# A change to a kernel

A Trainium2 kernel in raw Bass. Each change is traced through the code before it is run; then its result is given, and at the end why.

## The inputs

From the reference program:

~~~python
D_MODEL = 1024
BATCH = 1
SEQ = 256
DEPTH = 2
CTX_LEN = 256
GRID_W = 64
N_MIXERS = 4
Q_BLOCK = 128
ROPE_THETA = 10000.0
NORM_EPS = 1e-6
N_MOD = 9
D_FF = 2816
NEG_INF = -1e30
DA_QK_DIM = 64
DA_HEADS = D_MODEL // (2 * DA_QK_DIM)
DA_V_DIM = 2 * DA_QK_DIM
DA_QKV = 2 * DA_HEADS * 2 * DA_QK_DIM + DA_HEADS * DA_V_DIM
GA_HEAD_DIM = 128
GA_HEADS = D_MODEL // GA_HEAD_DIM
GA_KV_HEADS = 2
MLA_HEADS = 16
MLA_Q_RANK = 256
MLA_KV_RANK = 128
MLA_NOPE_DIM = 64
MLA_ROPE_DIM = 32
MLA_V_DIM = 64
SWA_HEAD_DIM = 64
SWA_HEADS = D_MODEL // SWA_HEAD_DIM
SWA_KV_HEADS = 2
WINDOW = 128
BAND = Q_BLOCK + 2 * WINDOW
DEPTH_2 = 1
HEAD_DIM = 64
DSA_GROUPS = ((128, 1), (512, 4), (2048, 16))
DSA_HEADS_PER_GROUP = 4
DSA_HEADS = DSA_HEADS_PER_GROUP * len(DSA_GROUPS)
MOBA_HEADS = 8
MOBA_BLOCK = 256
MOBA_TOPK = 3
MOBA_Q_CHUNK = 64
D_FF_2 = ((8 * D_MODEL // 3 + 127) // 128) * 128
DSA_WIDTH = DSA_HEADS * HEAD_DIM
MOBA_WIDTH = MOBA_HEADS * HEAD_DIM
EPS = 1e-6
NEG = -1e30
def setup_inputs(seed=0):
    out = dict(first_inputs(seed))
    for name, value in second_inputs(seed + 1).items():
        if name != "x":
            out[name + "_2"] = value
    return out
def setup_inputs(seed=0):
    import zlib
    import numpy as np
    out = dict(_drawn_inputs(seed))
    spreads = {}
    factors = {'da_subln': 4.321,
     'ga_q_norm': 8.0,
     'ga_k_norm': 8.0,
     'norm_ffn1_2': 8.0,
     'norm_mix_2': 8.0,
     'norm_ffn2_2': 23.447,
     'norm_final_2': 8.123}
    for name, (base, spread) in spreads.items():
        noise = np.random.default_rng([zlib.crc32(name.encode()), seed]).standard_normal(out[name].shape)
        drawn = base * np.exp(spread * noise) if base else spread * noise
        out[name] = __import__('jax').numpy.asarray(drawn.astype(out[name].dtype))
    for name, factor in factors.items():
        out[name] = (out[name] * factor).astype(out[name].dtype)
    return out
~~~

## The kernel

This version passes the check below. Parts that the changes do not touch are left out, as marked.

~~~python
import numpy as np
import concourse.bass as bass
import concourse.mybir as mybir
D = 1024
CH = D // 128
CTX, SEQ = 256, 256
TOK = CTX + SEQ
FULL, LAT = slice(0, TOK), slice(CTX, TOK)
DFF = 2816
FCH = DFF // 128
EPS = 1e-6
MASKED = -1e30
GRID_W = 64
THETA = 10000.0
RING = 6
AHEAD = 4
TW = 1024
DA_HEADS, DA_QK = 8, 64
GA_HEADS, GA_KV, GA_DIM = 8, 2, 128
DSA_GROUPS = ((128, 1), (512, 4), (2048, 16))
DSA_HPG = 4
MOBA_HEADS, HEAD64 = 8, 64
LAMBDA_INIT = 0.2
MODS = 9 * CH
ADA_SLOTS = 4
ADA_FIRST = 2 * CH
ADA_FREE = 4
ADA_OUT = (3, 3, 3, 3, 2, 2)
COL = {}
# ... lines 30 to 34 left out
NCOL = _at
TAB = {"ident": 0, "rot": 128, "da_cos": 256, "da_sin": 512, "ga_cos": 768, "ga_sin": 1024}
NTAB = 1280
DIST = {("dsa", 0): 0, ("dsa", 1): 384, ("moba", 0): 1152, ("moba", 1): 1280}
NDIST = 1536
def halves(tok):
    return [LAT, slice(0, CTX)] if tok == FULL else [LAT]
# ... lines 42 to 45 left out
    ada, at = {}, ADA_FIRST
# ... lines 47 to 53 left out
    out, t, f, norms, sums, gated, pieces = [], 0, 0, 0, 0, 0, 0
    for n, (kind, tok_in, tok_out, layer, part) in enumerate(spec):
# ... lines 56 to 77 left out
def out_pieces(kind, tok):
    if tok == LAT:
        return [(j, LAT, {"ffn": 4 + j % 2, "b2": j % 2, "ga": (0, 1, 4, 5)[j % 4]}[kind]) for j in range(CH)]
    first, banks = (6, (4, 5, 0, 1)) if kind == "ffn" else (2, (4, 5, 0, 1))
    tail = [(j, half) for half in halves(FULL) for j in range(first, CH)]
    return [(j, FULL, 4 + j % 2 if kind == "ffn" else j) for j in range(first)] \
        + [(j, half, banks[i % 4]) for i, (j, half) in enumerate(tail)]
def out_parts(kind):
    return [(0, 8), (8, 15), (15, 22)] if kind == "ffn" else [(0, 8)]
FILL_UNITS = 3
FILL_KEPT = {"da": 4, "ga": 2, "b2": 0}
def mixer_plan(kind, t0):
    sets, t, idx, U = [], t0, 0, 0
    def item(what, s, g, tok, **more):
        nonlocal t, idx
        it = {"what": what, "s": s, "g": g, "tok": tok, "t": t, "idx": idx, "norm": False, "rope": False, **more}
        t, idx = t + 1, idx + 1
        return it
# ... lines 96 to 104 left out
        for h in range(GA_HEADS):
            g = h // (GA_HEADS // GA_KV)
            items = []
            if h % (GA_HEADS // GA_KV) == 0:
                kv = [item("k", h, 0, FULL, norm=True, rope=True, par=g % 2), item("v", h, 0, FULL, par=g % 2)]
                items += kv
            items.append(item("q", h, 0, LAT, norm=True, rope=True, par=0, place=h % 3))
            sets.append({"s": h, "items": items, "q": items[-1:], "k": kv[:1], "v": kv[1:],
                         "units": [{"qt": qt, "keys": TOK, "ocol": qt * 128} for qt in (2, 3)]})
    else:
        for s in range(6):
            ng = 3 if s < 2 else 1
            items = [item(w, s, g, LAT, par=s % 2) for g in range(ng) for w in "qkv"]
            sets.append({"s": s, "items": items, "q": items[0::3], "k": items[1::3], "v": items[2::3],
                         "units": [{"qt": qt, "j": j, "keys": 128 * (qt + 1), "ocol": (2 * j + qt) * 128}
                                   for j in (0, 1) for qt in (1, 0)]})
    for st in sets:
        st["first_unit"] = U
        for u in st["units"]:
            u.update(U=U, set=st, tiles=u["keys"] // 128)
            U += 1
        st["last_unit"] = U - 1
    order, turns, ropes, norms, clock, pending = [], 0, 0, 0, 0, []
    heads = done = 0
    def add(op, x):
        nonlocal turns, ropes, norms, heads
        entry = [op, x, None]
        if op in ("ss", "rot", "vtr", "T", "oss"):
            entry[2] = turns
            turns += 1
        if op == "rot":
            ropes += 1
            x["rope_n"] = ropes
        if op == "ss":
            norms += 1
            x["norm_n"] = norms
        if op in ("ss", "vtr", "oss"):
            x["turn"] = entry[2]
        if op == "oss":
            heads += 1
        order.append(entry)
    def add_T(u):
        u["blocks"] = [(g, kt) for g in range(len(u["set"]["v"])) for kt in range(u["tiles"])]
        u["turns"] = []
        for a in range(0, len(u["blocks"]), 4):
            u["turns"].append(turns)
            add("T", (u, a, min(a + 4, len(u["blocks"]))))
        u["turn"] = turns - 1
    def add_part(part):
        nonlocal clock
        add("proj", part)
        clock += 1
        it, _, k1 = part
        if k1 == CH:
            if it["norm"] or it["rope"] or it["what"] == "v":
                pending.append(("ss" if it["norm"] else "rot" if it["rope"] else "vtr", it, clock + 2))
    def prepare(n):
        op, it, _ = pending.pop(n)
        add(op, it)
        if op == "ss":
            pending.append(("rot", it, clock + 2))
    def prepare_due():
        for n, (_, _, due) in enumerate(pending):
            if due <= clock:
                prepare(n)
                return
    def prepare_all(of):
        while True:
            n = next((n for n, (_, it, _) in enumerate(pending) if any(it is o for o in of)), None)
            if n is None:
                return
            prepare(n)
    def parts(s):
        if s >= len(sets):
            return []
        return [(it, k, k + 2) for it in sets[s]["items"] if it["idx"] not in begun for k in range(0, CH, 2)]
# ... lines 181 to 195 left out
    units = [u for st in sets for u in st["units"]]
# ... lines 197 to 199 left out
        last = sets[-1]["s"]
        filler = [(d, k, min(k + 2, last), min(k + 2, last)) for k in range(0, last, 2) for d in range(2)]
    kept = FILL_KEPT[kind]
    def fill(count):
        nonlocal clock
        while count and len(filler) > kept and filler[0][3] <= done:
            add("early", filler.pop(0)[:3])
            clock += 1
            count -= 1
    LAG = 2
    for U in range(len(units) + LAG):
# ... lines 211 to 216 left out
            nxt, n, nu = parts(st["s"] + ahead), U - st["first_unit"], len(st["units"])
            mine = nxt[n * len(nxt) // nu:(n + 1) * len(nxt) // nu]
        fills = 1 if not mine and U >= len(units) - FILL_UNITS else 0
        third = -(-len(mine) // 3)
        if old:
            add_T(old)
        if 1 <= U <= len(units):
            add("C", units[U - 1])
        for part in mine[:third]:
            add_part(part)
        fill(fills)
        prepare_due()
        if u:
            if U == st["first_unit"]:
                prepare_all(st["q"] + st["k"])
            add("S", u)
        for part in mine[third:2 * third]:
            add_part(part)
        fill(fills)
        prepare_due()
        if old:
            if old["U"] == old["set"]["first_unit"]:
                prepare_all(old["set"]["v"])
            add("PV", old)
            if old["U"] == old["set"]["last_unit"]:
                if old["set"]["s"]:
                    prepare_all(sets[old["set"]["s"] - 1:old["set"]["s"]])
                add("O", old["set"])
                if kind == "da":
                    pending.append(("oss", old["set"], clock + 2))
                else:
# ... lines 248 to 260 left out
def build(nc, A):
    F32, F32R = mybir.dt.float32, mybir.dt.float32r
    ACT, ALU, AX = mybir.ActivationFunctionType, mybir.AluOpType, mybir.AxisListType
    BLOCKS, COLS = sub_blocks()
    N_TILES = len(COLS)
    END = {"n": len(BLOCKS), "np": BLOCKS[-1]["np"] + 1, "layer": None}
    EXP_SET, SILU_SET, SIG_SET = "natural_log_exp_and_others", "silu_and_others", "sigmoid_and_others"
# ... lines 268 to 273 left out
    def region(start):
        at = [start]
        def take(name, shape, dt=F32):
            t = nc.alloc_sbuf_tensor_at(name, [128, *shape], dt, offset=at[0])
            at[0] += (int(np.prod(shape)) * 4 + 31) // 32 * 32
            return t
        return take, at
# ... lines 281 to 306 left out
    take, at = region(GU0)
    q_st, k_st = take("q_st", [2, 768]), take("k_st", [2, 768])
# ... lines 309 to 319 left out
    take, at = region(MIX0)
# ... lines 321 to 331 left out
    take, at = region(MISC0)
# ... lines 333 to 346 left out
    psum = nc.alloc_psum_tensor("psum", [128, 8, 512], F32)
    PVB, SUMS, RSTD = 2, 6, 7
    ITEM_BANKS = (2, 3, 4, 5)
    PAIR_BANKS = (2, 4, 0)
    TURN = (3, 7)
# ... lines 352 to 365 left out
    shift_sum, shift_ready = sem("shift_sum"), sem("shift_ready")
    lam_sum, lam_exp, lam_ready, lam_step = sem("lam_sum"), sem("lam_exp"), sem("lam_ready"), sem("lam_step")
    h_ready, hsq_ready, hacc_ready, hss_ready = sem("h_ready"), sem("hsq_ready"), sem("hacc_ready"), sem("hss_ready")
    lat_done = sem("lat_done")
    ln_done, rstd_h_ready, rstd_y_ready = sem("ln_done"), sem("rstd_h_ready"), sem("rstd_y_ready")
    v1_ready, uhi_ready, ulo_ready = sem("v1_ready"), sem("uhi_ready"), sem("ulo_ready")
    gate_scaled, up_scaled = sem("gate_scaled"), sem("up_scaled")
    silu_ready, g_ready, ghi_ready, gu_ready = sem("silu_ready"), sem("g_ready"), sem("ghi_ready"), sem("gu_ready")
    y_evac, ysq_ready, yacc_ready, yss_ready = sem("y_evac"), sem("ysq_ready"), sem("yacc_ready"), sem("yss_ready")
    sqsum_zero, ymul_ready = sem("sqsum_zero"), sem("ymul_ready")
    out_ready, out_done = sem("out_ready"), sem("out_done")
    MS = {}
    for kind in ("da", "ga", "b2"):
        MS[kind] = {name: sem(f"{kind}_{name}") for name in (
            "proj_evac", "turn_ready", "turn_free0", "turn_free1", "rs_ready", "normed", "qk_ready", "s_ready", "biased",
            "max_part", "max_ready", "exp_done", "recip", "comb_part", "pc_ready", "pv_ready", "osq_ready",
            "o_evac", "on_ready", "ohi_ready", "olo_ready")}
    sig_ready, gate_part, gate_sum, mhi_ready, merged_ready = (sem("sig_ready"), sem("gate_part"), sem("gate_sum"),
                                                               sem("mhi_ready"), sem("merged_ready"))
    PAIR0, ADA0 = 2, 2
    def conds(b):
        if b["layer"] is None:
            return [(b["tok"], None)]
        both = [(slice(0, CTX), 2 * b["layer"] + 1), (LAT, 2 * b["layer"])]
        return [x for x in both if b["tok"] in (FULL, x[0])]
    def width(tok):
        return tok.stop - tok.start
    def ada_tile(phase, slot):
        if phase == "output":
            return ada_out[:, slot, :]
        return (ada_hi if slot < 2 else ada_lo)[:, slot % 2, :]
    def first_tile(n):
        return first_a[:, n, :] if n < 7 else first_b[:, n - 7, :]
    def u_count(b, p, c):
        return 2 * c + p + 1 if b["n"] == 0 else CH * (b["up"] + p) + c + 1
    def other(tok):
        return slice(0, CTX) if tok == LAT else LAT
    def v_count(b, p, c):
        return 2 * c + p + 1 if b["n"] == 0 else CH * (b["vp"] + p) + c + 1
    def plain_gain(b, c):
        g = COL["norm2"] + b["part"] * CH + c
        return col[:, g:g + 1]
    def shift_of(b, m, c):
        n = MODS * b["layer"] + 3 * b["part"] * CH + c
        return mcol[:, m % 2, n:n + 1]
    def sq_of(c, tok):
        return sq[:, c % 2, tok]
    def tail_of(b, half):
        return [i for i, (_, tok, _) in enumerate(b["pieces"]) if tok == half]
    def bank_before(b, i):
        return max((k for k in range(i) if b["pieces"][k][2] == b["pieces"][i][2]), default=None)
    def piece_end(b, i):
        j, tok, _ = b["pieces"][i]
        if b["split"] and tok == LAT:
            splits = [x for x in BLOCKS if x["split"] and x["n"] < b["n"]]
            return lat_done, sum(len(tail_of(x, LAT)) for x in splits) + tail_of(b, LAT).index(i) + 1
        parts = len(out_parts(b["kind"]))
        return tile_used, b["t_out"] + parts * (j + 1)
    LATE = {"ffn": {"m": 0, "v3": 1}, "da": {"r1": 0, "r4": 1, "m": 2, "v0": 3, "v2": 4, "v4": 5}}
    def late_piece(b, point):
        n = LATE[b["kind"]].get(point) if b["split"] else None
        return None if n is None else tail_of(b, halves(FULL)[1])[n]
    HEADS_AT = {"r3": 0, "r6": 1, "m": 2, "v0": 3, "v4": 4, "v7": 5}
    def pair_bank(m):
        return PAIR_BANKS[m % 3]
    def item_bank(it, n_first):
        return ITEM_BANKS[it["idx"]] if it["idx"] < n_first else it["idx"] % 2
    plans = {b["kind"]: mixer_plan(b["kind"], b["t_body"]) for b in BLOCKS if b["kind"] != "ffn"}
    def item_stage(it):
        n = width(it["tok"])
        off = it.get("place", it["g"]) * SEQ
        if it["what"] == "v":
            return vT[:, off:off + n]
        return (q_st if it["what"] == "q" else k_st)[:, it["par"], off:off + n]
    def latents(it):
        n = width(it["tok"])
        off = it.get("place", it["g"]) * SEQ + n - SEQ
        return (q_st if it["what"] == "q" else k_st)[:, it["par"], off:off + SEQ]
    def v_tile(it, kt):
        off = it["g"] * SEQ + kt * 128
        return v_st[:, it["par"], off:off + 128]
    def scores_of(kind, u):
        b0 = 4 + 2 * (u["U"] % 2)
        if kind == "da":
            return psum[:, 4:6, 0:u["keys"]]
        n = u["keys"] * len(u["set"]["v"])
        return psum[:, b0:b0 + 2, :].rearrange("p a b -> p (a b)")[:, 0:n]
    def pv_bank(kind, s):
        return 5 if kind == "ga" and s % 2 else PVB
    def turn_freed(S, turn):
        return S[f"turn_free{turn % 2}"], turn // 2 + 1
    def slope_col(kind, u, g):
        s = u["set"]["s"]
        n = DSA_HPG * g + 2 * s + u["j"] if s < 2 else len(DSA_GROUPS) * DSA_HPG + 2 * (s - 2) + u["j"]
        c = COL["slopes"] + n
        return col[:, c:c + 1]
    def lag_of(kind):
        return 1 if kind == "da" else 2
    def exps_through(kind, U):
        return (2 if kind == "da" else 1) * (U + 1)
    block_cm = nc.Block()
    block = block_cm.__enter__()
    @block.sync
    def _(sp):
# ... lines 470 to 473 left out
        def load_ada(phase, n, slot):
            if n >= ADA_FIRST + ADA_SLOTS:
                sp.wait_ge(m_done, n - ADA_SLOTS + 1)
            sp.dma_start(ada_tile(phase, slot), A["ada_w"][n]).then_inc(ada_landed[slot], 16)
        def load(src, t):
            if t >= RING:
                sp.wait_ge(tile_used, t - RING + 1)
            sp.dma_start(w_raw[:, t % RING, 0:COLS[t]], src).then_inc(raw_landed[t % RING], 16)
        def load_whole(dram, t0, n0, n1):
            for n in range(n0, n1):
                load(dram[n], t0 + n)
# ... lines 485 to 537 left out
        def rest(t):
            slot, cols = t % RING, COLS[t]
            pool.wait_ge(hi_ready, t + 1)
            step = TW // 4 if any(0 <= t - b["t_body"] < RING for b in BLOCKS) else cols
            for a in range(0, cols, step):
                w = slice(a, a + step)
                last = pool.tensor_tensor(w_lo[:, slot, w], w_raw[:, slot, w], w_hi[:, slot, w].bitcast(F32), ALU.subtract)
            last.then_inc(lo_ready, 1)
        def rests(t, end):
            for n in range(t, end):
                rest(n)
        rests(0, N_TILES)
    @block.scalar
    def _(act):
        logs = [0]
        scalar = nc.scalar
        def head(t):
            slot, cols = t % RING, COLS[t]
            act.wait_ge(raw_landed[slot], 16 * (t // RING + 1))
            scalar.activation(w_hi[:, slot, 0:cols], w_raw[:, slot, 0:cols], ACT.Copy).then_inc(hi_ready, 1)
        def tile_done(t):
            act.wait_ge(tile_used, t + 1)
        made = [0]
        def heads_to(t):
            while made[0] <= min(t, N_TILES - 1):
                head(made[0])
                made[0] += 1
        def refill(t):
            heads_to(t + AHEAD)
        def rstd_of(out, ss, scale, ready, freed=None, log=None):
            log = out if log is None else log
            ln = scalar.activation(log, ss, ACT.Ln, bias=eps, scale=scale)
            if freed is not None:
                ln.then_inc(*freed[:1], 1)
                act.wait_ge(*freed)
            else:
                ln.then_inc(ln_done, 1)
                logs[0] += 1
                act.wait_ge(ln_done, logs[0])
            scalar.activation(out, log, ACT.Exp, scale=-0.5).then_inc(ready, 1)
# ... lines 578 to 584 left out
        def square(nb, p, tok, c):
            act.wait_ge(h_ready, CH * (nb["np"] + p) + c + 1)
            if c >= 2:
                act.wait_ge(hacc_ready, (CH - 1) * (nb["np"] + p) + max(c - 2, 1))
            scalar.activation(sq_of(c, tok), h[:, c, tok], ACT.Square).then_inc(hsq_ready, 1)
        def rstd_h(nb, p, tok):
            act.wait_ge(hss_ready, nb["np"] + p + 1)
            total, kept = psum[:, RSTD, tok], rstd[:, tok]
            out, log = (kept, total) if nb.get("raw") else (total, kept)
            rstd_of(out, psum[:, SUMS, tok], 1.0 / D, rstd_h_ready, log=log)
        def rstd_y(b, p, tok):
            act.wait_ge(yss_ready, b["gp"] + p + 1)
            rstd_of(psum[:, SUMS, tok], psum[:, SUMS, tok], 1.0 / D, rstd_y_ready, log=rstd[:, tok])
        def u_high(nb, p, tok, c):
            if nb["raw"]:
                act.wait_ge(h_ready, CH * (nb["np"] + p) + c + 1)
                scalar.activation(u_hi[:, c, tok], h[:, c, tok], ACT.Identity, scale=plain_gain(nb, c)).then_inc(uhi_ready, 1)
                return
            act.wait_ge(v1_ready, v_count(nb, p, c))
            if nb["layer"] is None:
                scalar.activation(u_hi[:, c, tok], v1[:, c % 4, tok], ACT.Copy).then_inc(uhi_ready, 1)
            else:
                (_, m), = conds({**nb, "tok": tok})
                scalar.activation(u_hi[:, c, tok], v1[:, c % 4, tok], ACT.Identity, bias=shift_of(nb, m, c))\
                      .then_inc(uhi_ready, 1)
# ... lines 610 to 629 left out
        def piece_square(b, i):
            _, tok, bank = b["pieces"][i]
            act.wait_ge(*piece_end(b, i))
            if b["pc"] + i >= 2:
                act.wait_ge(yacc_ready, b["pc"] + i - 1)
            scalar.activation(sq[:, i % 2, tok], psum[:, bank, tok], ACT.Square).then_inc(ysq_ready, 1)
        def transition(b, nb):
            t0 = nb["t_body"] if nb["n"] < len(BLOCKS) else N_TILES
            def at(point):
                i = late_piece(b, point)
                if i is not None:
                    piece_square(b, i)
                if b["split"] and point in HEADS_AT:
                    heads_to(t0 + HEADS_AT[point])
# ... lines 644 to 710 left out
        def mixer(b):
            kind = b["kind"]
            S = MS[kind]
# ... lines 714 to 731 left out
            for op, x, turn in order:
# ... lines 733 to 744 left out
                elif op == "S":
                    U = x["U"]
                    act.wait_ge(S["max_ready"], U + 1)
                    if U >= 2:
                        act.wait_ge(S["pc_ready"], U - 1)
# ... lines 750 to 783 left out
        def gates(b):
            scalar.preload_act_table_set(SIG_SET)
            t0 = b["t_body"] + 30
            for j in range(CH):
                for n, sig in ((0, sig_a), (1, sig_b)):
                    tile_done(t0 + 3 * j + n)
                    scalar.activation(sig[:, j % 2, :], psum[:, 4 * (j % 2) + n, 0:SEQ], ACT.Sigmoid).then_inc(sig_ready, 1)
                    refill(t0 + 3 * j + n)
                tile_done(t0 + 3 * j + 2)
                refill(t0 + 3 * j + 2)
            scalar.preload_act_table_set(EXP_SET)
# ... lines 795 to 805 left out
    def _(dve):
# ... lines 807 to 812 left out
        for c in range(1, CH):
# ... lines 814 to 817 left out
            vec.tensor_tensor(sq_first[:, c, :] if c == CH - 1 else total, sq_first[:, 0, :] if c == 1 else total,
                              sq_first[:, c, :], ALU.add).then_inc(first_sum, 1)
        dve.wait_ge(consts_in, 32)
        for m in range(2):
# ... lines 822 to 825 left out
        def dot(tile, c, q, junk, out, behind=1):
            dve.wait_ge(ada_dot, q - behind + ADA0)
            vec.tensor_tensor_reduce(out=psum[:, junk:junk + 2, :].rearrange("p a b -> p (a b)"), in0=tile,
                                     in1=silu_c[:, c, :], scale=1.0, scalar=0.0, op0=ALU.mult, op1=ALU.add,
                                     accum_out=out).then_inc(ada_dot, 1)
        FIRST_DOTS = 2 * CH
        def dots_before(n):
            return FIRST_DOTS + 2 * (n - ADA_FIRST)
        def ada(tile, n, junk):
            dve.wait_ge(m_done, n - 1)
            for c in range(2):
                if junk == SUMS:
                    dot(tile, c, dots_before(n) + c, junk, ada_sum[:, n % 2, c:c + 1], 0)
                else:
                    dot(tile, c, dots_before(n) + c, junk + 2 * c, ada_sum[:, n % 2, c:c + 1])
            dve.wait_ge(ada_dot, dots_before(n + 1) + ADA0)
            bias = COL["ada_b"] + n
            vec.tensor_scalar(mcol[:, :, n:n + 1], ada_sum[:, n % 2, :].rearrange("p (c o) -> p c o", o=1),
                              col[:, bias:bias + 1], None, ALU.add).then_inc(m_done, 1)
        def ada_tile_in(n, slot):
            dve.wait_ge(ada_landed[slot], 16 * (1 + (n - ADA_FIRST) // ADA_SLOTS))
        n_coefs = [0]
        def ada_finish(n0, n1):
            dve.wait_ge(m_done, n1)
            for layer in range(2):
                for part in range(3):
# ... lines 852 to 854 left out
                    for c in range(2):
                        n = 3 * (2 * layer + c) + part
                        if n0 < scale + CH <= n1:
                            vec.scalar_tensor_tensor(out=a_col[:, n, :], in0=mcol[:, c, scale:scale + CH], scalar=1.0,
                                                     in1=col[:, pre:pre + CH], op0=ALU.add, op1=ALU.mult).then_inc(coefs, 1)
                            n_coefs[0] += 1
                        if n0 < gate + CH <= n1:
# ... lines 862 to 867 left out
        def norm_gain(b, m, c):
            if m is None:
                return plain_gain(b, c)
            return a_col[:, 3 * m + b["part"], c:c + 1]
        def hacc(nb, p, tok, c):
            if c == 0:
                return
            done = (CH - 1) * (nb["np"] + p) + c - 1
            dve.wait_ge(hsq_ready, CH * (nb["np"] + p) + c + 1)
            if c > 1:
                dve.wait_ge(hacc_ready, done)
            total = psum[:, RSTD, tok]
            out = sq_of(c, tok) if c == CH - 1 else total
            vec.tensor_tensor(out, sq_of(0, tok) if c == 1 else total, sq_of(c, tok), ALU.add).then_inc(hacc_ready, 1)
        def v_part(nb, p, tok, c, r=None):
            (_, m), = conds({**nb, "tok": tok})
            vec.scalar_tensor_tensor(out=v1[:, c % 4, tok], in0=h[:, c, tok], scalar=norm_gain(nb, m, c),
                                     in1=psum[:, RSTD, tok] if r is None else r[:, tok],
                                     op0=ALU.mult, op1=ALU.mult).then_inc(v1_ready, 1)
        def u_low(nb, p, tok, c):
            (_, m), = conds({**nb, "tok": tok})
            dve.wait_ge(uhi_ready, u_count(nb, p, c))
            if nb["raw"]:
                last = vec.scalar_tensor_tensor(out=u_lo[:, c, tok], in0=h[:, c, tok], scalar=plain_gain(nb, c),
                                                in1=u_hi[:, c, tok].bitcast(F32), op0=ALU.mult, op1=ALU.subtract)
            elif nb["layer"] is None:
                last = vec.tensor_tensor(u_lo[:, c, tok], v1[:, c % 4, tok], u_hi[:, c, tok].bitcast(F32), ALU.subtract)
            else:
                last = vec.scalar_tensor_tensor(out=u_lo[:, c, tok], in0=v1[:, c % 4, tok], scalar=shift_of(nb, m, c),
                                                in1=u_hi[:, c, tok].bitcast(F32), op0=ALU.add, op1=ALU.subtract)
            last.then_inc(ulo_ready, 1)
        def residual_mul(b, p, tok, c):
            if c >= 2:
                dve.wait_ge(h_ready, CH * (b["rp"] + p) + c - 1)
            vec.tensor_tensor(psum[:, SUMS + c % 2, other(tok)], y[:, c, tok], psum[:, SUMS, tok], ALU.mult)\
               .then_inc(ymul_ready, 1)
        def residual_add(b, p, tok, c):
            dve.wait_ge(ymul_ready, CH * (b["gp"] + p) + c + 1)
            vec.tensor_tensor(h[:, c, tok], psum[:, SUMS + c % 2, other(tok)], h[:, c, tok], ALU.add).then_inc(h_ready, 1)
        def piece(b, i):
            j, tok, bank = b["pieces"][i]
            dve.wait_ge(*piece_end(b, i))
            dve.wait_ge(ysq_ready, b["pc"] + i + 1)
            if b["pc"] + i:
                dve.wait_ge(yacc_ready, b["pc"] + i)
            vec.tensor_tensor(sqsum[:, tok], sqsum[:, tok], sq[:, i % 2, tok], ALU.add).then_inc(yacc_ready, 1)
            for part, m in conds({**b, "tok": tok}):
                gate = g_col[:, 3 * m + b["part"], j:j + 1]
                last = vec.tensor_scalar(y[:, j, part], psum[:, bank, part], gate, None, ALU.mult)
            last.then_inc(y_evac, 1)
        def transition(b, nb):
            def at(point):
                i = late_piece(b, point)
                if i is not None:
                    piece(b, i)
# ... lines 923 to 953 left out
        def first_norm(b):
            one_more, g = stat[:, 0, :], COL["norm_g"]
            bias = COL["ada_b"] + CH
            vec.tensor_scalar(one_more, col[:, bias:bias + CH], 1.0, None, ALU.add).then_inc(scale_step, 1)
            dve.wait_ge(scale_step, 1)
            dve.wait_ge(silu_c_ready, 1)
# ... lines 960 to 979 left out
            dve.wait_ge(lam_step, 1)
            vec.tensor_scalar(neg_lam, small[:, 6:7], -LAMBDA_INIT, None, ALU.add).then_inc(lam_ready, 1)
        def ffn_body(b):
            tok, f = b["tok"], b["f"]
# ... lines 984 to 1013 left out
        def output(b):
            n, tok = b["n"], b["tok_out"]
            if b["layer"] is None:
                nb = BLOCKS[n + 1] if n + 1 < len(BLOCKS) else END
                weight = 1.0 if b["part"] == 1 else 0.5
                for i, (j, _, bank) in enumerate(b["pieces"]):
                    dve.wait_ge(*piece_end(b, i))
                    vec.scalar_tensor_tensor(out=h[:, j, tok], in0=psum[:, bank, tok], scalar=weight,
                                             in1=h[:, j, tok], op0=ALU.mult, op1=ALU.add).then_inc(h_ready, 1)
                    if j:
                        hacc(nb, 0, LAT, j - 1)
# ... lines 1025 to 1042 left out
        def mixer(b):
            kind = b["kind"]
            S = MS[kind]
# ... lines 1046 to 1051 left out
            def combine(u):
                U = u["U"]
                n = u["keys"] * (len(u["set"]["v"]) if kind == "b2" else 1)
                maps = 2 if kind == "da" else 1
                dve.wait_ge(S["exp_done"], exps_through(kind, U))
                vec.reciprocal(stat[:, U % 4, 6:6 + maps], stat[:, U % 4, 4:4 + maps]).then_inc(S["recip"], 1)
                dve.wait_ge(S["recip"], U + 1)
                if U >= 2:
                    dve.wait_ge(S["turn_ready"], t_turn[U - 2] + 1)
                out = pcomb[:, U % 2, 0:n]
                if kind != "da":
                    vec.tensor_scalar(out, prob[:, U % 2, 0:n], stat[:, U % 4, 6:7], None, ALU.mult).then_inc(S["pc_ready"], 1)
                    return
                vec.tensor_tensor(stat[:, U % 4, 7:8], stat[:, U % 4, 7:8], neg_lam, ALU.mult)
                vec.tensor_scalar(prob[:, U % 2, 0:n], prob[:, U % 2, 0:n], stat[:, U % 4, 6:7], None, ALU.mult)\
                   .then_inc(S["comb_part"], 1)
                dve.wait_ge(S["comb_part"], U + 1)
                vec.scalar_tensor_tensor(out=out, in0=prob[:, U % 2, 512:512 + n], scalar=stat[:, U % 4, 7:8],
                                         in1=prob[:, U % 2, 0:n], op0=ALU.mult, op1=ALU.add).then_inc(S["pc_ready"], 1)
            dve.wait_ge(tables_in, 16)
            if kind == "da":
# ... lines 1073 to 1075 left out
            for op, x, turn in order:
# ... lines 1077 to 1082 left out
                elif op == "rot":
# ... lines 1084 to 1088 left out
                    vec.tensor_tensor(rope_a[:, :], latents(x), cos, ALU.mult)
                    vec.tensor_tensor(rope_b[:, :], psum[:, TURN[turn % 2], 0:SEQ], sin, ALU.mult).then_inc(turn_freed(S, turn)[0], 1)
                    dve.wait_ge(*turn_freed(S, turn))
                    vec.tensor_tensor(latents(x), rope_a[:, :], rope_b[:, :], ALU.add).then_inc(S["qk_ready"], 1)
                elif op == "vtr":
                    dve.wait_ge(S["turn_ready"], turn + 1)
                    n = width(x["tok"])
                    vec.tensor_copy(v_st[:, x["par"], x["g"] * SEQ:x["g"] * SEQ + n], psum[:, TURN[turn % 2], 0:n])\
                       .then_inc(turn_freed(S, turn)[0], 1)
                elif op == "C":
                    combine(x)
                elif op == "S":
                    U = x["U"]
                    dve.wait_ge(S["s_ready"], U + 1)
                    maps = 2 if kind == "da" else 1
                    if kind == "b2":
                        if U >= 2:
                            dve.wait_ge(S["exp_done"], U - 1)
                        n, ng = x["keys"], len(x["set"]["v"])
                        d0 = DIST["dsa" if ng > 1 else "moba", x["qt"]]
                        for g in range(ng):
                            vec.scalar_tensor_tensor(out=sbias[:, U % 2, g * n:g * n + n], in0=dist[:, d0 + g * n:d0 + g * n + n],
                                                     scalar=slope_col(kind, x, g), in1=scores_of(kind, x)[:, g * n:g * n + n],
                                                     op0=ALU.mult, op1=ALU.add).then_inc(S["biased"], 1)
                        biased += ng
                        x["biased"] = biased
                        dve.wait_ge(S["biased"], biased)
                        src = sbias[:, U % 2, 0:ng * n]
                    else:
                        src = scores_of(kind, x)
                    vec.tensor_reduce(stat[:, U % 4, 0:maps], src, AX.X, ALU.max, negate=True).then_inc(S["max_part"], 1)
                    dve.wait_ge(S["max_part"], U + 1)
                    vec.tensor_scalar(stat[:, U % 4, 2:2 + maps], stat[:, U % 4, 0:maps], scale, None, ALU.mult)\
                       .then_inc(S["max_ready"], 1)
                elif op == "T":
                    u, _, _ = x
                    t_turn[u["U"]] = u["turn"]
                elif op == "O":
                    dve.wait_ge(S["pv_ready"], x["last_unit"] + 1)
                    s = x["s"]
                    if kind == "da":
                        dve.wait_ge(S["osq_ready"], s + 1)
                        if s:
                            dve.wait_ge(S["olo_ready"], s)
# ... lines 1133 to 1153 left out
        def gates(b):
            t0 = b["t_body"] + 30
            for j in range(CH):
# ... lines 1157 to 1162 left out
                dve.wait_ge(gate_part, j + 1)
                vec.tensor_tensor(mg[:, j % 2, :], sig_a[:, j % 2, :], sig_b[:, j % 2, :], ALU.add).then_inc(gate_sum, 1)
                dve.wait_ge(gate_sum, j + 1)
                vec.tensor_copy(mg_hi[:, j, :], mg[:, j % 2, :]).then_inc(mhi_ready, 1)
# ... lines 1167 to 1184 left out
    def _(pe):
        mm = nc.tensor.matmul
        pe.wait_ge(set_up, 2)
        def blocks(slot, out, moving, ks, first=0, start=True, stop=True, ready=None, rest_ready=None):
            for n, k in enumerate(ks):
                if ready is not None:
                    ready(k)
                w = slice((first + n) * 128, (first + n + 1) * 128)
                x_hi, x_lo = moving(k)
                mm(out, w_hi[:, slot, w], x_hi, start=start and n == 0, stop=False)
                mm(out, w_lo[:, slot, w], x_hi, start=False, stop=False)
                if rest_ready is not None:
                    rest_ready(k)
                last = mm(out, w_hi[:, slot, w], x_lo, start=False, stop=stop and n == len(ks) - 1)
            return last
        def split(t):
            pe.wait_ge(lo_ready, t + 1)
            return t % RING
        def y_sum(b, p):
            tok = halves(b["tok_out"])[p]
            pe.wait_ge(yacc_ready, b["pc"] + tail_of(b, tok)[-1] + 1)
            if last_norm(b, p):
                pe.wait_ge(rstd_h_ready, last_norm(b, p))
            mm(psum[:, SUMS, tok], ones[:, :], sqsum[:, tok], start=True, stop=True).then_inc(yss_ready, 1)
        def last_norm(b, p):
            return BLOCKS[b["n"] + 1]["np"] + p
        def h_sum(nb, p, tok=None):
            tok = tok or halves(FULL)[p]
            pe.wait_ge(hacc_ready, (CH - 1) * (nb["np"] + p + 1))
            mm(psum[:, SUMS, tok], ones[:, :], sq_of(CH - 1, tok), start=True, stop=True).then_inc(hss_ready, 1)
        def normed(tok):
            return lambda k: (u_hi[:, k, tok], u_lo[:, k, tok])
        def keep_clock(bank):
            for _ in range(8):
                mm(psum[:, bank, 0:128], ones[:, :], ones[:, :], start=True, stop=True)
        def u_chunk(b, p):
            return {"ready": lambda k: pe.wait_ge(uhi_ready, u_count(b, p, k)),
                    "rest_ready": lambda k: pe.wait_ge(ulo_ready, u_count(b, p, k))}
        def first_phase(b, tiles, extra=()):
# ... lines 1224 to 1227 left out
            def run(p, t, bank, ks):
                if p == 0 and t not in waited:
                    waited.add(t)
                    pe.wait_ge(lo_ready, t + 1)
                half = parts[p]
                return blocks(t % RING, psum[:, bank, half], normed(half), ks, first=ks[0], start=ks[0] == 0,
                              stop=ks[-1] == CH - 1, **u_chunk(b, p))
            def ends(n, p):
                if p == len(parts) - 1:
                    full = [i for i, (_, _, tok) in enumerate(tiles) if tok == b["tok"]]
                    return len(tiles) - n if n == full[-1] else 1
                return 0
            def done(last, count):
                if count:
                    last.then_inc(tile_used, count)
# ... lines 1243 to 1281 left out
        def start_phase(b, tiles):
            pe.wait_ge(silu_t_ready, 1)
            pe.wait_ge(first_sum, CH - 1)
            mm(psum[:, SUMS, :], ones[:, :], sq_first[:, CH - 1, :], start=True, stop=True).then_inc(first_sum, 1)
            def shift(c):
                pe.wait_ge(shift_in[c], 16)
                if c == 0:
                    pe.wait_ge(first_rstd, 1)
                if c >= 2:
                    pe.wait_ge(shift_ready, c - 1)
                for k in range(CH):
                    last = mm(psum[:, SUMS + c % 2, 0:2], first_tile(CH + c)[:, k * 128:(k + 1) * 128], silu_t[:, k, :],
                              start=k == 0, stop=k == CH - 1)
                last.then_inc(shift_sum, 1)
            def run(t, bank, tok, k):
                if k == 0:
                    pe.wait_ge(lo_ready, t + 1)
                last = blocks(t % RING, psum[:, bank, tok], normed(tok), [k], first=k, start=k == 0, stop=k == CH - 1,
                              **u_chunk(b, 1))
                if k == CH - 1:
                    last.then_inc(tile_used, 1)
# ... lines 1303 to 1363 left out
                            if i in late and hook[0] == late.index(i) and k0 < hook[1] < k1:
                                blocks(slot, psum[:, bank, tok], moving(tok), range(at, hook[1]), first=at - k0,
                                       start=at == 0, stop=False)
                                at = hook[1]
                                run()
                        last = blocks(slot, psum[:, bank, tok], moving(tok), range(at, k1), first=at - k0,
                                      start=at == 0, stop=ends, ready=None if i else ready)
                    if not (b["split"] and tok == LAT):
                        last.then_inc(tile_used, 1)
                    elif ends:
                        last.then_inc(lat_done, 1)
        def mixer(b):
            kind = b["kind"]
            S = MS[kind]
            order, n_items, n_first = plans[kind]
            biased = 0
            pe.wait_ge(tables_in, 16)
            freed = {}
            def item_ready(it):
                if it["rope"]:
                    pe.wait_ge(S["qk_ready"], it["rope_n"])
                else:
                    pe.wait_ge(S["proj_evac"], it["idx"] + 1)
            def turn_wait(turn):
                if turn == 0:
                    pe.wait_ge(S["proj_evac"], 2)
                if turn >= 2:
                    pe.wait_ge(*turn_freed(S, turn - 2))
            for op, x, turn in order:
                if op == "first":
                    first_phase(b, [(it["t"], item_bank(it, n_first), it["tok"]) for it in x])
# ... lines 1395 to 1408 left out
                elif op == "rot":
# ... lines 1410 to 1413 left out
                    turn_wait(turn)
                    mm(psum[:, TURN[turn % 2], 0:SEQ], rot, latents(x), start=True, stop=True).then_inc(S["turn_ready"], 1)
                elif op == "vtr":
                    pe.wait_ge(S["proj_evac"], x["idx"] + 1)
                    turn_wait(turn)
                    src = item_stage(x)
                    for kt in range(width(x["tok"]) // 128):
                        last = nc.tensor.transpose(psum[:, TURN[turn % 2], kt * 128:(kt + 1) * 128],
                                                   src[:, kt * 128:(kt + 1) * 128], ident)
                    last.then_inc(S["turn_ready"], 1)
                elif op == "S":
                    U, st, n = x["U"], x["set"], x["keys"]
                    if U == 0:
                        pe.wait_ge(S["proj_evac"], n_first)
                    for it in st["q"] + st["k"]:
                        if U == st["first_unit"]:
                            item_ready(it)
                    if kind == "b2":
                        if U >= 2:
                            pe.wait_ge(S["biased"], freed[U - 2])
                        biased += len(st["v"])
                        freed[U] = biased
                    elif U >= lag_of(kind):
                        pe.wait_ge(S["exp_done"], exps_through(kind, U - lag_of(kind)))
                    out = scores_of(kind, x)
                    if kind == "ga":
                        q = latents(st["q"][0])[:, x["qt"] * 128 - CTX:x["qt"] * 128 - CTX + 128]
                        last = mm(out, q, k_st[:, st["k"][0]["par"], 0:n], start=True, stop=True)
                    elif kind == "da":
                        for m in range(2):
                            rows = slice(64 * m, 64 * m + 64)
                            q = q_st[rows, st["q"][0]["par"], x["qt"] * 128:x["qt"] * 128 + 128]
                            last = mm(out[:, m, :], q, k_st[rows, st["k"][0]["par"], 0:n], start=True, stop=True)
                    else:
                        rows = slice(64 * x["j"], 64 * x["j"] + 64)
                        for g in range(len(st["v"])):
                            q0 = g * SEQ + x["qt"] * 128
                            last = mm(out[:, g * n:g * n + n], q_st[rows, st["q"][g]["par"], q0:q0 + 128],
                                      k_st[rows, st["k"][g]["par"], g * SEQ:g * SEQ + n], start=True, stop=True)
                    last.then_inc(S["s_ready"], 1)
                elif op == "T":
                    u, a, e = x
                    pe.wait_ge(S["pc_ready"], u["U"] + 1)
                    turn_wait(turn)
                    for n in range(a, e):
                        last = nc.tensor.transpose(psum[:, TURN[turn % 2], (n - a) * 128:(n - a + 1) * 128],
                                                   pcomb[:, u["U"] % 2, n * 128:(n + 1) * 128], ident)
                    last.then_inc(S["turn_ready"], 1)
                elif op == "PV":
                    st, U = x["set"], x["U"]
                    done = x["turns"] + [it["turn"] for it in st["v"]]
                    for bank in range(2):
                        if any(n % 2 == bank for n in done):
                            pe.wait_ge(*turn_freed(S, max(n for n in done if n % 2 == bank)))
                    if U == st["first_unit"] and st["s"]:
# ... lines 1469 to 1471 left out
                        elif kind == "da":
                            pe.wait_ge(S["o_evac"], st["s"])
                            pe.wait_ge(S["osq_ready"], st["s"])
                        else:
                            pe.wait_ge(S["olo_ready"], st["s"])
                    for n, (g, kt) in enumerate(x["blocks"]):
                        last = mm(psum[:, pv_bank(kind, st["s"]), x["ocol"]:x["ocol"] + 128], v_tile(st["v"][g], kt),
                                  probT[:, U % 2, n * 128:(n + 1) * 128], start=n == 0, stop=n == len(x["blocks"]) - 1)
                    last.then_inc(S["pv_ready"], 1)
                elif op == "early":
                    d, k0, k1 = x
# ... lines 1483 to 1496 left out
                elif op == "oss":
                    pe.wait_ge(S["osq_ready"], x["s"] + 1)
                    turn_wait(turn)
                    mm(psum[:, TURN[turn % 2], :], ones[:, :], o_sq[:, :], start=True, stop=True).then_inc(S["turn_ready"], 1)
        def gates(b):
            t0 = b["t_body"] + 30
            branch = lambda k: (y_hi[:, k, :], y_lo[:, k, :])
            def chunk(j, early=False):
                bank = 4 * (j % 2)
                if not early:
                    pe.wait_ge(merged_ready, j + 1)
                    for n in range(2):
                        t = t0 + 3 * j + n
                        blocks(split(t), psum[:, bank + n, 0:SEQ], normed(LAT), range(CH)).then_inc(tile_used, 1)
                slot = split(t0 + 3 * j + 2)
                if early:
                    pe.wait_ge(MS["b2"]["olo_ready"], 6)
                blocks(slot, psum[:, bank + 2, 0:SEQ], branch, range(0, 2))
                blocks(slot, psum[:, bank + 3, 0:SEQ], branch, range(2, 6), first=2).then_inc(tile_used, 1)
            for j in range(CH):
                chunk(j, early=j == 0)
# ... lines 1518 to 1534 left out
def _tiles(w):
    k, m = w.shape
    return np.ascontiguousarray(w.reshape(k // 128, 128, m // 128, 128).transpose(2, 1, 0, 3).reshape(m // 128, 128, k))
def _columns(v):
    return v.reshape(-1, CH, 128).transpose(2, 0, 1).reshape(128, -1)
def _tables():
# ... lines 1541 to 1546 left out
    def rope(dim):
        n = dim // 4
        pos = np.arange(SEQ)
        freqs = (f32(THETA) ** (-np.arange(n, dtype=f32) / f32(n))).astype(f32)
        ang = np.concatenate([(pos // GRID_W).astype(f32)[:, None] * freqs, (pos % GRID_W).astype(f32)[:, None] * freqs], 1)
        ang = np.repeat(ang, 2, axis=1)
        ang = np.tile(ang, (1, 128 // dim)).T
        return [np.cos(ang).astype(f32), np.sin(ang).astype(f32)]
# ... lines 1555 to 1557 left out
    def table(ok):
        return np.where(ok, -delta, f32(MASKED) * 1e3).astype(f32)
# ... lines 1560 to 1562 left out
    for qt in range(2):
        parts += [d[qt * 128:qt * 128 + 128, 0:128 * (qt + 1)] for d in dsa]
    for qt in range(2):
        parts.append(moba[qt * 128:qt * 128 + 128, 0:128 * (qt + 1)])
    dist = np.concatenate(parts, axis=1)
    def slopes(n):
        return (f32(2.0) ** (f32(-8.0) * np.arange(1, n + 1, dtype=f32) / f32(n))).astype(f32)
    sl = np.concatenate([slopes(len(DSA_GROUPS) * DSA_HPG), slopes(MOBA_HEADS)])
    return np.ascontiguousarray(tables), np.ascontiguousarray(dist), np.broadcast_to(sl, (128, 20))
def kernel(**inputs):
    import concourse.bacc as bacc
    from concourse.bass_utils import run_bass_kernel_spmd
    I = {k: np.asarray(v) for k, v in inputs.items()}
# ... lines 1576 to 1582 left out
    X = {"columns": col, "tables": tables, "dist": dist}
# ... lines 1584 to 1597 left out
    per = GA_HEADS // GA_KV
# ... lines 1599 to 1608 left out
    for name, a in X.items():
        arrays[f"in_{name}"] = np.ascontiguousarray(a)
        A[name] = nc.dram_tensor(f"in_{name}", list(a.shape), mybir.dt.float32, kind="ExternalInput").ap()
    A["out"] = nc.dram_tensor("out", [128, CH, SEQ], mybir.dt.float32, kind="ExternalOutput").ap()
# ... lines 1613 to 1617 left out
~~~

## The check

Each version is built for the chip and then run in the instruction-level simulator with its race detector on. The run must end, and the outputs must be finite and agree with the reference within bounds. A version can fail by a data race, a semaphore race, a deadlock, NaN or inf, wrong values, a read of memory that it has not written, or a refusal by the build. The simulator fills memory that was never written with NaN and refuses most reads of bytes that still belong to an earlier tile.

## Change 1, to the kernel above

~~~diff
--- before.py
+++ after.py
@@ -117,7 +117,7 @@
             items = [item(w, s, g, LAT, par=s % 2) for g in range(ng) for w in "qkv"]
             sets.append({"s": s, "items": items, "q": items[0::3], "k": items[1::3], "v": items[2::3],
                          "units": [{"qt": qt, "j": j, "keys": 128 * (qt + 1), "ocol": (2 * j + qt) * 128}
-                                   for j in (0, 1) for qt in (1, 0)]})
+                                   for qt in (1, 0) for j in (0, 1)]})
     for st in sets:
         st["first_unit"] = U
         for u in st["units"]:
@@ -229,7 +229,11 @@
         if u:
             if U == st["first_unit"]:
                 prepare_all(st["q"] + st["k"])
-            add("S", u)
+            if kind != "b2":
+                add("S", u)
+            elif U % 2 == 0:
+                add("S", u)
+                add("S", units[U + 1])
         for part in mine[third:2 * third]:
             add_part(part)
         fill(fills)
@@ -449,7 +453,10 @@
         if kind == "da":
             return psum[:, 4:6, 0:u["keys"]]
         n = u["keys"] * len(u["set"]["v"])
-        return psum[:, b0:b0 + 2, :].rearrange("p a b -> p (a b)")[:, 0:n]
+        if kind == "b2":
+            n0 = u["U"] % 2 * n
+            return psum[:, 4:7, :].rearrange("p a b -> p (a b)")[:, n0:n0 + n]
+        return psum[:, b0, 0:n]
     def pv_bank(kind, s):
         return 5 if kind == "ga" and s % 2 else PVB
     def turn_freed(S, turn):
@@ -1429,10 +1436,12 @@
                         if U == st["first_unit"]:
                             item_ready(it)
                     if kind == "b2":
-                        if U >= 2:
-                            pe.wait_ge(S["biased"], freed[U - 2])
                         biased += len(st["v"])
                         freed[U] = biased
+                        if U % 2:
+                            continue
+                        if U >= 2:
+                            pe.wait_ge(S["biased"], freed[U - 1])
                     elif U >= lag_of(kind):
                         pe.wait_ge(S["exp_done"], exps_through(kind, U - lag_of(kind)))
                     out = scores_of(kind, x)
@@ -1445,11 +1454,14 @@
                             q = q_st[rows, st["q"][0]["par"], x["qt"] * 128:x["qt"] * 128 + 128]
                             last = mm(out[:, m, :], q, k_st[rows, st["k"][0]["par"], 0:n], start=True, stop=True)
                     else:
-                        rows = slice(64 * x["j"], 64 * x["j"] + 64)
                         for g in range(len(st["v"])):
-                            q0 = g * SEQ + x["qt"] * 128
-                            last = mm(out[:, g * n:g * n + n], q_st[rows, st["q"][g]["par"], q0:q0 + 128],
-                                      k_st[rows, st["k"][g]["par"], g * SEQ:g * SEQ + n], start=True, stop=True)
+                            for pair in st["units"][U - st["first_unit"]:][:2]:
+                                rows = slice(64 * pair["j"], 64 * pair["j"] + 64)
+                                q0 = g * SEQ + x["qt"] * 128
+                                last = mm(scores_of(kind, pair)[:, g * n:g * n + n], q_st[rows, st["q"][g]["par"], q0:q0 + 128],
+                                          k_st[rows, st["k"][g]["par"], g * SEQ:g * SEQ + n], start=True, stop=True)
+                        last.then_inc(S["s_ready"], 2)
+                        continue
                     last.then_inc(S["s_ready"], 1)
                 elif op == "T":
                     u, a, e = x
~~~

### Trace

1. The diff, hunk by hunk.
 - Hunk 1: the `b2` units of a set go from (j0,qt1),(j0,qt0),(j1,qt1),(j1,qt0) to (j0,qt1),(j1,qt1),(j0,qt0),(j1,qt0). It touches `units`, `ocol` and `keys`.
 - Hunk 2: for `b2`, `S` of U and U+1 are both added at even U and none at odd U.
 - Hunk 3: `scores_of` for `b2` becomes a slice of PSUM banks 4 to 6, at column `U % 2 * n`. For `ga` it becomes `psum[:, b0, 0:n]`.
 - Hunk 4: on the PE, odd `b2` units only update `biased` and `freed`. Even ones wait on `freed[U - 1]`.
 - Hunk 5: the even unit issues both units' matmuls, alternating j0 and j1 (rows 0-63 and 64-127), then increments `s_ready` by 2.

2. Shapes of the scores. For s<2, `len(st["v"])` is 3. With qt=1, n is 768: the even unit has columns 0-767 and the odd one 768-1535. That is exactly the 1536 columns of `psum[:, 4:7, :]`. With qt=0, n is 384: columns 0-383 and 384-767. For s>=2, n is 256 or 128, and both units lie in bank 4. Does a matmul cross a bank? The odd qt=1 unit starts at 768, 1024 and 1280, each 256 wide, so the pieces end at 1024, 1280 and 1536. The odd qt=0 pieces are 384-511, 512-639 and 640-767. None crosses column 512 or 1024 of the flat view.

3. Does `ga` change? `keys` is `TOK`, 512, with one `v`, so `n = u["keys"] * len(u["set"]["v"])` is 512. Bank 4 or bank 6 in full is what the old slice gave. `da` returns earlier. Both are unchanged.

4. Can bank 7, a `TURN` bank, meet scores? The view ends with bank 6, so neither (3, 7) nor `PVB` 2 is touched. Projections after the first items use `it["idx"] % 2`, banks 0 and 1. The first items use banks 2 to 5, and `if U == 0: pe.wait_ge(S["proj_evac"], n_first)` is still ahead of the first pair. Bank 6 is `SUMS`. It is now first written by unit 0's pair instead of unit 1, but also behind that wait. The evacuation's own waits are left out.

5. Semaphore counts on the PE. U=0: `biased` 3, `freed[0]=3`, both units written, `s_ready` 2. U=1: `freed[1]=6`, continue. U=2: `freed[2]=9`, wait `biased >= freed[1] = 6`, so both earlier reads by VectorE are finished before bank 4 is rewritten. U=8, first of s=2: `freed[7]` is 24 and the wait asks for 24. U=22: `freed[21]=24+14=38`. VectorE adds `ng` increments per unit, so 38 is reached after unit 21. VectorE's `s_ready >= U + 1` for U=0 and U=1 is met by 2, after both units' last matmul. Matmuls complete in program order by the Trainium skill's TensorE page, so one increment on the last is sound for completion.

6. Could the double `S` deadlock? At U=2 the order is T(0), C(1), S(2), S(3), PV(0). At U=3 it is T(1), C(2), PV(1). VectorE for S(3) waits `exp_done >= 2`, and C(1) has already required 2. ScalarE for S(3) waits `pc_ready >= 2`, which C(1) supplies earlier in the list. PE for S(2) waits on biases of S(1), also earlier. At the tail, S(22) and S(23) are added together, then C(22), C(23) and their T and PV entries follow. No wait reaches forward in the common order, so no cycle appears.

7. Are two-slot buffers overwritten early? `sbias[:, U % 2]` of unit 3 replaces unit 1's after `exp_done >= 2`. `prob` slot 1 is rewritten for unit 3 after `pc_ready >= 2`, that is after C(1) read it. `stat` has four slots, and slot 3 of unit 3 is reused at unit 7, after C(3) by way of `pc_ready`. `pcomb` is written in C(U) after `t_turn[U - 2]`, and T(U-2) precedes C(U) in the list. These hold.

8. Does the new unit order spoil results? `ocol` is computed from j and qt, so PV still fills the same four 128-column places. `slope_col` uses `u["j"]` and dist uses `x["qt"]`. Both units of a pair share qt, so `x["qt"]` and `n = x["keys"]` in the shared matmuls fit both. First units are multiples of 4, so `st["units"][U - st["first_unit"]:][:2]` is {0,1} or {2,3}. In sets 0 and 1 the T block counts are now 6, 6, 3, 3 instead of 6, 3, 6, 3, and the turns are numbered while the plan is built. Values agree.

9. How are j0 and j1 written on the PE array? `rows = slice(64 * pair["j"], ...)` picks different row tiles for adjacent matmuls. The Trainium skill's PSUM page says two TensorE writes from different row tiles of one tiling mode into one bank and quadrant raise a collision, or give silently wrong sums, and that software has to synchronise them. Program order is not enough, because different row groups run concurrently. Which banks does each pair use?
 - s<2, qt=1: j0 bank 4, j1 bank 5, j0 bank 4, j1 bank 6, j0 bank 5, j1 bank 6. Neighbours differ, though bank 5 is shared three places apart.
 - s<2, qt=0: g=0 puts j0 in columns 0-127 of bank 4 and j1 in 384-511 of bank 4. These are adjacent instructions with different row tiles and one bank. g=1 gives j0 at 128-255 of bank 4 and j1 at 512-639 of bank 5.
 - s>=2, qt=1: j0 at 0-255 and j1 at 256-511, both in bank 4. qt=0: 0-127 and 128-255, both in bank 4.
 The outputs cover all 128 partitions, so all quadrants coincide. No wait stands between the two `mm` calls.

10. Did the earlier code order such writes? The old unit 1 (j0) used bank 6 and unit 2 (j1) banks 4 and 5. A bank returned to the other row tile only after `pe.wait_ge(S["biased"], freed[U - 2])`, which follows completion of the older matmuls. The removed separation is therefore what kept row tiles apart. In `da`, `out[:, m, :]` gives the two row tiles separate banks 4 and 5. The new `b2` code has neither protection.

11. Is any bit state harmed apart from that? Every score is a single matmul with `start=True, stop=True`, and nothing accumulates later. Clearing a neighbour's bits leaves its data, so in strict order the values would be right.

12. Weighing. Counts, buffers, the order list and the bank limits close. The fault standing is the unordered pair of TensorE writes from row tiles 0 and 64 into bank 4, first at unit 2 of set 0 and in every pair of sets 2 to 5. It is a PSUM bank conflict by the chip's rule. Whether the detector models conflicts between two writes of one engine is the remaining doubt: if it takes the queue as ordered, the version would pass with right values. The forecast is a bank conflict reported as a data race.

Verdict before the run: it fails with a data race (chance of passing: 42 in 100).

### Result

The version failed with a data race.

~~~text
PsumBankConflict: PSUM bank conflict (core 0): PE WRITE(psum) and the earlier PE WRITE(psum) both use PSUM bank 5, partitions 0-31, and nothing orders them: the earlier instruction is PE instruction #10984 and engine PE is only synchronized with PE instructions through #10962. PSUM collision: two Tensor Engine matmuls from different row tiles (stationary operands at SBUF partitions 64 and 0, tiling mode 64x128) write the same PSUM bank quadrant (partitions 0-127 and 0-127) without ordering. The PE array runs different row tiles of one tiling mode concurrently; on trn2 this is NRT error 1004 (PSUM_COLLISION) at 4 or more fp32 columns per matmul and silently wrong sums at 1-2 columns.
Prior Instruction I-23878 :  PE Matmult out=[dt.float32@psum_set+2816:[[4096, 128], [1, 256]]] in=[dt.float32@k_st_65_set+98304:[[1536, 64], [1, 256]], dt.float32@q_st_64_set+98432:[[1536, 64], [1, 128]]] start_tensor_calc=True stop_tensor_calc=True tile_size=(64, 128) tile_position=(64, 0) 
Current Instruction I-23881 :  PE Matmult out=[dt.float32@psum_set+2560:[[4096, 128], [1, 256]]] in=[dt.float32@k_st_65_set+512:[[1536, 64], [1, 256]], dt.float32@q_st_64_set+640:[[1536, 64], [1, 128]]] start_tensor_calc=True stop_tensor_calc=True tile_size=(64, 128) tile_position=(0, 0) 
~~~

## Trying a fix

Step 9 found this: row tiles 0 and 64 share a bank unordered. The message's prior write, offset 2816, is j1's g=0 at view column 768; the current one, 2560, is j0's g=2 at column 512, both in bank 5. Step 12's `qt=0` and later-set pairs share bank 4 likewise.

~~~diff
--- before.py
+++ after.py
@@ -371,5 +371,5 @@
     lam_sum, lam_exp, lam_ready, lam_step = sem("lam_sum"), sem("lam_exp"), sem("lam_ready"), sem("lam_step")
     h_ready, hsq_ready, hacc_ready, hss_ready = sem("h_ready"), sem("hsq_ready"), sem("hacc_ready"), sem("hss_ready")
-    lat_done = sem("lat_done")
+    lat_done, pair_step = sem("lat_done"), sem("pair_step")
     ln_done, rstd_h_ready, rstd_y_ready = sem("ln_done"), sem("rstd_h_ready"), sem("rstd_y_ready")
     v1_ready, uhi_ready, ulo_ready = sem("v1_ready"), sem("uhi_ready"), sem("ulo_ready")
@@ -455,5 +455,5 @@
         n = u["keys"] * len(u["set"]["v"])
         if kind == "b2":
-            n0 = u["U"] % 2 * n
+            n0 = u["U"] % 2 * max(n, 512)
             return psum[:, 4:7, :].rearrange("p a b -> p (a b)")[:, n0:n0 + n]
         return psum[:, b0, 0:n]
@@ -1455,5 +1455,8 @@
                             last = mm(out[:, m, :], q, k_st[rows, st["k"][0]["par"], 0:n], start=True, stop=True)
                     else:
+                        shared = n * len(st["v"]) > 512
                         for g in range(len(st["v"])):
+                            if shared and g == 2:
+                                pe.wait_ge(pair_step, st["s"] + 1)
                             for pair in st["units"][U - st["first_unit"]:][:2]:
                                 rows = slice(64 * pair["j"], 64 * pair["j"] + 64)
@@ -1461,4 +1464,6 @@
                                 last = mm(scores_of(kind, pair)[:, g * n:g * n + n], q_st[rows, st["q"][g]["par"], q0:q0 + 128],
                                           k_st[rows, st["k"][g]["par"], g * SEQ:g * SEQ + n], start=True, stop=True)
+                                if shared and g == 0 and pair is not x:
+                                    last.then_inc(pair_step, 1)
                         last.then_inc(S["s_ready"], 2)
                         continue
~~~

Pairs of at most 384 columns per unit now use banks 4 and 5 separately. The 768-column pairs keep banks 4 to 6; `pair_step` reaches 1 and 2 in sets 0 and 1 and orders j1's g=0 before j0's g=2 in bank 5. `s_ready` still rises only after both units, so VectorE never reads bank 5 during a write of the same pair. One more semaphore and left-out waits are the remaining risk, a modest one. Chance of passing: 88 in 100.

The patched version passed the check.

The run confirms that a separate bank for j1, and `pair_step` where bank 5 stays shared, clear the reported conflict; the patched version was not run on a chip. This cures the fault. The two measures were tested only together. In sets 0 and 1 at qt=1, j0's g=2, and j1's g=2 queued behind it, can no longer overlap j1's g=0. The alternation of row tiles remains, and the printed code shows no other place to mend.

## Why change 1 failed

The deciding rule is in the message and on the Trainium skill's PSUM page: different row tiles of one tiling mode run concurrently, and software has to order their writes to one bank and quadrant. The kernel before the change kept j0 and j1 apart by alternating score banks and by `pe.wait_ge(S["biased"], freed[U - 2])` before reuse. A chip can be harmed too: the conflicting matmuls have 128 or 256 columns each, above the 4 from which error 1004 is raised (not run).

The trace in hindsight. The forecast was right, and step 9 decided it.

Step 12 ranks too narrowly. It names bank 4 and unit 2 of set 0, but the first conflict is in the pair of units 0 and 1, in bank 5. Step 9 had listed that reuse as "bank 5 is shared three places apart" and step 12 did not carry it over. Step 10's "neither protection" holds only within a pair: between pairs the wait on `freed[U - 1]` still orders the reuse of a bank.

The result settles step 12's doubt: the checker does model two writes of one engine. The bank 4 conflicts at qt=0 and in sets 2 to 5 follow from the code but were not reported by the failing run. The patched version removes them by giving j1 bank 5. Step 4 noted that the evacuation waits are left out.

To carry over. When a change interleaves matmuls whose operands start at different row tiles, list the PSUM bank of every one and require separate banks, or a completion wait or an explicit drain, wherever different row tiles of one tiling mode share a bank and quadrant, including matmuls that are not neighbours.
